# A change to a kernel

A Trainium2 kernel in Tile for eight cores. Each change is traced through the code before it is run; then its result is given, and at the end why.

## The inputs

From the reference program:

~~~python
D_MODEL = 1024
BATCH = 1
SEQ = 1024
DEPTH = 1
GRID_W = 64
D_MIX = 2 * D_MODEL
SSM_HEADS = 16
SSM_HEAD_DIM = 64
D_SSM = SSM_HEADS * SSM_HEAD_DIM
SSM_GROUPS = 2
HEADS_PER_GROUP = SSM_HEADS // SSM_GROUPS
D_STATE = 128
D_CONV = 5
CHUNK = 128
CONV_DIM = D_SSM + 2 * SSM_GROUPS * D_STATE
NA_HEADS = 16
NA_HEAD_DIM = 64
D_NA = NA_HEADS * NA_HEAD_DIM
NA_MAX_ROWS = 8
NA_COLS = 16
D_FF = 4 * D_MODEL
PROJ_DIM = D_SSM + CONV_DIM + 2 * SSM_HEADS + 3 * D_NA
EPS = 1e-5
kernel_name = "hymba_ssd_natten_sqrelu_block"
_drawn_inputs = setup_float32
def setup_float32(seed: int = 0) -> dict:
    key = jax.random.key(0)
    ks = jax.random.split(key, 20)
    f32 = jnp.float32
    L = DEPTH
    nrm = lambda k, shape, s: jax.random.normal(k, shape, f32) * s
    dt0 = jnp.exp(jax.random.uniform(ks[4], (L, 2, SSM_HEADS), f32, np.log(1e-3), np.log(1e-1)))
    dt_bias = dt0 + jnp.log(-jnp.expm1(-dt0))
    a_log = jnp.log(jax.random.uniform(ks[5], (L, 2, SSM_HEADS), f32, 1.0, 16.0))
    return {
        "x": jax.random.normal(ks[0], (BATCH, SEQ, D_MODEL), f32),
        "norm_mix_w": 1.0 + nrm(ks[1], (L, D_MODEL), 0.02),
        "w_in": nrm(ks[2], (L, D_MODEL, PROJ_DIM), D_MODEL ** -0.5),
        "conv_w": nrm(ks[3], (L, D_CONV, CONV_DIM), D_CONV ** -0.5),
        "conv_b": nrm(ks[6], (L, CONV_DIM), 0.02),
        "dt_bias_fwd": dt_bias[:, 0],
        "dt_bias_bwd": dt_bias[:, 1],
        "a_log_fwd": a_log[:, 0],
        "a_log_bwd": a_log[:, 1],
        "d_skip": 1.0 + nrm(ks[7], (L, SSM_HEADS), 0.02),
        "ssm_norm_w": 1.0 + nrm(ks[8], (L, D_SSM), 0.02),
        "q_norm_w": 1.0 + nrm(ks[9], (L, NA_HEAD_DIM), 0.02),
        "k_norm_w": 1.0 + nrm(ks[10], (L, NA_HEAD_DIM), 0.02),
        "rel_pos_bias": nrm(ks[11], (L, NA_HEADS, 2 * NA_MAX_ROWS - 1, 2 * NA_COLS - 1), 0.1),
        "w_out": nrm(ks[12], (L, D_MIX, D_MODEL), D_MIX ** -0.5),
        "norm_mlp_w": 1.0 + nrm(ks[13], (L, D_MODEL), 0.02),
        "w_mlp_in": nrm(ks[14], (L, D_MODEL, D_FF), D_MODEL ** -0.5),
        "w_mlp_out": nrm(ks[15], (L, D_FF, D_MODEL), D_FF ** -0.5),
    }
def setup_float32(seed=0):
    import zlib
    import numpy as np
    out = dict(_drawn_inputs(seed))
    spreads = {}
    factors = {'norm_mix_w': 2.885,
     'conv_b': 2.881,
     'd_skip': 8.0,
     'ssm_norm_w': 5.012,
     'q_norm_w': 8.0,
     'k_norm_w': 8.0,
     'rel_pos_bias': 6.867,
     'norm_mlp_w': 3.349}
    for name, (base, spread) in spreads.items():
        noise = np.random.default_rng([zlib.crc32(name.encode()), seed]).standard_normal(out[name].shape)
        drawn = base * np.exp(spread * noise) if base else spread * noise
        out[name] = __import__('jax').numpy.asarray(drawn.astype(out[name].dtype))
    for name, factor in factors.items():
        out[name] = (out[name] * factor).astype(out[name].dtype)
    return out
def setup_inputs():
    return {k: jnp.asarray(v).astype(jnp.bfloat16) for k, v in setup_float32(0).items()}
~~~

## The kernel

This version passes the check below. Parts that the changes do not touch are left out, as marked.

~~~python
from concourse import mybir, bass
F32, BF, H16 = mybir.dt.float32, mybir.dt.bfloat16, mybir.dt.float16
AF = mybir.ActivationFunctionType
OP = mybir.AluOpType
AX = mybir.AxisListType
EPS = 1e-5
CORES = ("core_a", "core_b", "hbm")
def input_shard_spec():
    return {
        "rel_pos_bias": (None, CORES, None, None),
        "dt_bias_fwd": (None, CORES),
        "dt_bias_bwd": (None, CORES),
# ... lines 13 to 16 left out
def kernel(tc, ins, outs):
    nc = tc.nc
    G = [list(range(8))]
# ... lines 20 to 22 left out
    with es:
        es.enter_context(nc.allow_non_contiguous_dma(reason="column slices of weights"))
        P0 = es.enter_context(tc.tile_pool(name="p0", bufs=1, side="left"))
        DR = es.enter_context(tc.tile_pool(name="dram", bufs=1, space=bass.MemoryType.DRAM))
        PS = es.enter_context(tc.psum_pool(name="ps", bufs=1))
        def pst(shape, dtype=F32, tag="g", bufs=3):
            return PS.tile(shape, dtype, tag=tag, bufs=bufs, name=tag)
        es1 = contextlib.ExitStack()
        P1 = es1.enter_context(tc.tile_pool(name="p1", bufs=1, side="left"))
# ... lines 32 to 34 left out
        PN = esn.enter_context(tc.tile_pool(name="pn", bufs=1, side="right"))
        es2 = contextlib.ExitStack()
        P2 = es2.enter_context(tc.tile_pool(name="p2", bufs=1, side="right"))
# ... lines 38 to 52 left out
        def load_w(s, base):
            n = 132 if s == "v" else 128
            w = P1.tile([128, 8, n], BF, name="w_" + s)
            dq.dma_start(out=w[:, :, 0:128],
                         in_=w_in_d[0, :, bass.ds(pid * 128 + base, 128)].rearrange("(k p) n -> p k n", p=128))
            wseg[s] = w
        load_w("xs", 1024)
# ... lines 60 to 71 left out
        dtb = P0.tile([128, 4], BF, name="dtb")
        alog = P0.tile([128, 4], BF, name="alog")
        dsk = P0.tile([128, 1], BF, name="dsk")
        for d, nm in enumerate(("fwd", "bwd")):
            dq.dma_start(out=dtb[:, 2 * d:2 * d + 2], in_=ins["dt_bias_" + nm][0, :].partition_broadcast(128))
            dq.dma_start(out=alog[:, 2 * d:2 * d + 2], in_=ins["a_log_" + nm][0, :].partition_broadcast(128))
# ... lines 78 to 81 left out
        for i, nm in enumerate(("q_norm_w", "k_norm_w")):
            dq.dma_start(out=rowsB[30 + i:31 + i, :].rearrange("o (r d) -> o r d", d=64),
                         in_=ins[nm][0:1, :].unsqueeze(1).to_broadcast([1, 2, 64]))
        load_w("k", 3616)
        load_w("q", 2592)
        wv = wseg["v"]
# ... lines 88 to 93 left out
        bcr = P2.tile([128, 8, 2, 128], BF, name="bcr")
        esb = contextlib.ExitStack()
        cb_ = esb.enter_context(tc.collective(replica_groups=G, shared_outs=[bcr[:]], sems=1))
        (sb_,) = cb_.sems
        def const(cmp, cm, pat, name):
            t = P0.tile([128, 128], BF, name=name)
            nc.gpsimd.memset(t[:], 1.0)
            nc.gpsimd.affine_select(out=t[:], in_=t[:], pattern=[[pat, 128]], compare_op=cmp, fill=0.0,
                                    base=0, channel_multiplier=cm)
            return t
        identb = const(OP.is_equal, 1, -1, "identb")
        nc.scalar.preload_act_table_set("silu_and_others")
# ... lines 106 to 112 left out
        hT = P1.tile([128, 8, 1028], H16, name="hT")
        nc.gpsimd.memset(hT[:, :, 0:2], 0.0)
        nc.gpsimd.memset(hT[:, :, 1026:1028], 0.0)
        gpid = nc.gpsimd.partition_id()
        nc.gpsimd.dma_start(out=zr[:, 64:994], in_=ins["rel_pos_bias"][0].rearrange("h a b -> (h a b)").unsqueeze(0))
        Tr = P1.tile([64, 15, 48], BF, name="Tr")
        nc.vector.memset(Tr[:], 0.0)
        sel = P1.tile([64, 4, 128], BF, name="sel")
        nc.vector.memset(sel[:], 0.0)
        sela = P1.tile([64, 128], BF, name="sela")
        nc.vector.memset(sela[:], 0.0)
        mcol = P1.tile([64, 3, 32], BF, name="mcol")
        nc.vector.memset(mcol[:], 0.0)
        mrow = P1.tile([64, 4, 11], BF, name="mrow")
        nc.vector.memset(mrow[:], 0.0)
        for ii in range(4):
            if ii:
                nc.vector.memset(mrow[:, ii, 0:ii], -1e30)
            if ii < 3:
                nc.vector.memset(mrow[:, ii, ii + 8:11], -1e30)
        tri_le = const(OP.is_ge, -1, 1, "tri_le")
        tri_ge = const(OP.is_ge, 1, -1, "tri_ge")
        ones = P0.tile([128, 128], BF, name="ones")
        nc.vector.memset(ones[:], 1.0)
# ... lines 137 to 142 left out
        one_t = P0.tile([128, 1], F32, name="one_t")
        nc.vector.memset(one_t[:], 1.0)
        u = P2.tile([128, 1028], BF, name="u")
# ... lines 146 to 150 left out
        def sumsq(t, eng):
            if eng == "a":
                junk = P1.tile([128, 1024], BF, tag="junka", bufs=1, name="junka")
                nc.scalar.activation(out=junk[:], in_=xt[t][:], func=AF.Square, accum_out=ss[:, t:t + 1])
            else:
                junk = P1.tile([128, 1024], BF, tag="junkv", bufs=1, name="junkv")
                nc.vector.tensor_tensor_reduce(out=junk[:], in0=xt[t][:], in1=xt[t][:], scale=1.0, scalar=0.0,
                                               op0=OP.mult, op1=OP.add, accum_out=ss[:, t:t + 1])
            nc.gpsimd.tensor_scalar(rs[:, t:t + 1], ss[:, t:t + 1], 1.0 / 1024, EPS, op0=OP.mult, op1=OP.add)
            nc.gpsimd.tensor_tensor(out=rs[:, t:t + 1], in0=rs[:, t:t + 1], in1=nhalf[:], op=OP.pow)
        def scale_h(t):
            nc.vector.tensor_scalar(hs[t][:], xt[t][:], rs[:, t:t + 1], None, op0=OP.mult)
        def transp(t, tps):
            tt = t % 4
            for k in range(8):
                nc.tensor.transpose(tps[k // 2][:, k % 2, tt * 128:tt * 128 + 128], hs[t][:, k * 128:k * 128 + 128], identh[:])
        def evac(half, tps):
            for k in (0, 4, 1, 5, 2, 6, 3, 7):
                dst = hT[:, k, 2 + half * 512:2 + half * 512 + 512]
                if k < 4:
                    nc.vector.tensor_scalar(dst, tps[k // 2][:, k % 2, :], pcA[:, k:k + 1], None, op0=OP.mult)
                else:
                    nc.scalar.activation(out=dst, in_=tps[k // 2][:, k % 2, :], func=AF.Copy, scale=pcA[:, k:k + 1])
        def proj(seg, half, tag="g", bufs=3):
            ps = pst([128, 512], tag=tag, bufs=bufs)
            for k in range(8):
                nc.tensor.matmul(ps[:], lhsT=wseg[seg][:, k, :], rhs=hT[:, k, 2 + half * 512:2 + half * 512 + 512],
                                 start=(k == 0), stop=(k == 7))
            return ps
        def tpbanks():
            return [pst([128, 2, 512], H16) for _ in range(3)] + [pst([128, 2, 512], H16, tag="pv", bufs=1)]
        tps = tpbanks()
# ... lines 183 to 185 left out
        transp(0, tps)
        sumsq(2, "a")
        scale_h(1)
        transp(1, tps)
        sumsq(3, "v")
        pA = pst([128, 8], BF, tag="pt", bufs=1)
        nc.tensor.transpose(pA[:], rowsA[0:8, :], identb[0:8, 0:8])
        pcA = P0.tile([128, 24], F32, name="pcA")
        scale_h(2)
        nc.vector.tensor_copy(pcA[:, 0:8], pA[:])
        transp(2, tps)
        scale_h(3)
        transp(3, tps)
        sumsq(4, "a")
# ... lines 200 to 219 stand in the diff
            nc.tensor.transpose(pB[:, 0:32], rowsB[:], identb[0:32, 0:32])
            nc.tensor.transpose(pB[:, 32:48], rowsC[:], identb[0:16, 0:16])
            nc.vector.tensor_copy(pcB[:], pB[:, 0:32])
            nc.vector.tensor_copy(pcA[:, 8:24], pB[:, 32:48])
        diags = P2.tile([128, 25, 128], BF, name="diags")
        def mkdiag(js, eng="v"):
            for j in js:
                if eng == "v":
                    nc.vector.tensor_scalar(diags[:, j, :], identb[:], pcB[:, 5 + j:6 + j], None, op0=OP.mult)
                else:
                    nc.scalar.activation(out=diags[:, j, :], in_=identb[:], func=AF.Copy, scale=pcB[:, 5 + j:6 + j])
        V = PN.tile([128, 4, 4, 128], BF, name="V")
        COL0 = (0, 8, 24, 32)
        dtr = P2.tile([128, 4, 8], F32, name="dtr")
        VT = []
        def vproj(half):
            ps = pst([128, 512], tag="s", bufs=3)
            for k in range(8):
                nc.tensor.matmul(ps[:], lhsT=wv[:, k, 0:128], rhs=hT[:, k, 2 + half * 512:2 + half * 512 + 512],
                                 start=(k == 0), stop=(k == 7))
            src = ps[:].rearrange("p (r c) -> p r c", c=64)
            for b in range(4):
                o = VT[b // 2][:, b % 2, 2 * half:2 * half + 2, :].rearrange("p a (r c) -> p (a r) c", c=32)
# ... lines 243 to 247 left out
        def vtok(b2):
            tp = pst([128, 8, 128], BF, tag="s", bufs=3)
            for i in range(8):
                nc.tensor.transpose(tp[:, i, :], VT[b2][:, i // 4, i % 4, :], identb[:])
            nc.vector.tensor_copy(V[:, 2 * b2:2 * b2 + 2, :, :].rearrange("p a b c -> p (a b) c"), tp[:])
        tps = tpbanks()
        scale_h(4)
        xsp0 = proj("xs", 0, "s", 3)
        sz = P2.tile([128, 1024], BF, name="sz")
        transp(4, tps)
        sumsq(6, "a")
        scale_h(5)
        transp(5, tps)
        sumsq(7, "v")
        sa = scr[:]
        for h in range(2):
            src = bass.AP(sa.tensor, sa.offset + 64 + h * 465 - 16, [[1, 16], [31, 15], [1, 48]])
            nc.gpsimd.dma_start(out=Tr[h * 32:h * 32 + 16, :, :], in_=src)
        scale_h(6)
        nc.vector.tensor_copy(u[:, 2:514], xsp0[:])
        transp(6, tps)
        scale_h(7)
        zp0 = proj("z", 0, "s", 3)
        transp(7, tps)
        nc.scalar.activation(out=sz[:, 0:512], in_=zp0[:], func=AF.Silu)
        evac(1, tps)
        VT += [P1.tile([128, 2, 4, 128], BF, tag="h", bufs=4, name="VT") for _ in range(2)]
        vproj(0)
        param_cols()
# ... lines 277 to 285 stand in the diff
        nc.vector.tensor_copy(u[:, 514:1026], xsp1[:])
        mkdiag(range(15, 25))
        for b2 in range(2):
            ps = pst([128, 2, 132])
            for b in range(2):
                s = 2 * b2 + b
                for k in range(8):
# ... lines 293 to 319 stand in the diff
        for s in range(4):
            for j in range(5):
                nc.tensor.matmul(cp[:, s, :], lhsT=diags[:, 5 + 4 * j + s, :], rhs=ubc[:, s, j:j + 128],
                                 start=(j == 0), stop=(j == 4))
        for s in range(4):
            isC, g = s // 2, s % 2
            nc.scalar.activation(out=bcs[:, 4 * g:4 * g + 4, isC, :], in_=cp[:, s, :].unsqueeze(1).to_broadcast([128, 4, 128]),
                                 func=AF.Silu, bias=pcB[:, 1 + s:2 + s])
        xsT = P2.tile([128, 1024], BF, name="xsT")
        for half in range(2):
            cp = pst([128, 512], tag="s", bufs=3)
            for j in range(5):
# ... lines 332 to 358 stand in the diff
        nc.vector.tensor_scalar(dskd[:], identb[:], dskf[:], None, op0=OP.mult)
        qw8 = P0.tile([128, 1], F32, name="qw8")
        nc.vector.tensor_scalar(qw8[:], pcB[:, 30:31], pcB[:, 31:32], 0.125, op0=OP.mult, op1=OP.mult)
        kT = PN.tile([128, 1024], H16, name="kT")
        def qk_norm(s, half, ps):
            sq = PN.tile([128, 512], BF, tag="sq", bufs=2, name="sq")
            nc.scalar.activation(out=sq[:], in_=ps[:], func=AF.Square)
            return sq
        def qk_fin(s, half, ps, sq):
            sps = pst([128, 512], tag="s", bufs=3)
            nc.tensor.matmul(sps[:], lhsT=bd[:], rhs=sq[:], start=True, stop=True)
            ln = PN.tile([128, 512], F32, tag="sb", bufs=2, name="ln")
            nc.scalar.activation(out=sps[:], in_=sps[:], func=AF.Ln, scale=1.0 / 64, bias=eps_t[:])
            nc.scalar.activation(out=ln[:], in_=sps[:], func=AF.Exp, scale=-0.5)
            if s == "k":
                nc.vector.scalar_tensor_tensor(out=kT[:, half * 512:half * 512 + 512], in0=ps[:], scalar=qw8[:],
                                               in1=ln[:], op0=OP.mult, op1=OP.mult)
            else:
                for h in range(2):
                    r = slice(h * 64, h * 64 + 64)
                    for ah in range(2):
                        cs = slice(256 * ah, 256 * ah + 256)
                        nc.vector.tensor_tensor(
# ... lines 382 to 402 stand in the diff
            for c in range(8):
                src = xsT[:, c * 128:c * 128 + 128] if s == "xs" else bcr[:, c, 0, :]
                nc.tensor.transpose(tp[:, c, :], src, identb[:])
# ... lines 406 to 438 stand in the diff
        def state_unit(d, g4):
            order = list(range(8)) if d == 0 else list(range(7, -1, -1))
            ps = pst([128, 4, 128])
            for n4 in range(4):
                if g4 * 4 + n4 < 7:
                    c = order[g4 * 4 + n4]
                    nc.tensor.matmul(ps[:, n4, :], lhsT=tok["B"][:, c, :], rhs=xdec[:, c, d, :], start=True, stop=True)
            for n4 in range(4):
                idx = g4 * 4 + n4
                if idx == 7:
                    continue
                c, cn = order[idx], order[idx + 1]
                for h in range(2):
                    hh = slice(h * 64, h * 64 + 64)
                    nc.vector.scalar_tensor_tensor(out=Hs[:, cn, d, hh], in0=Hs[:, c, d, hh],
                                                   scalar=cd[:, 2 * d + h, c:c + 1], in1=ps[:, n4, hh],
                                                   op0=OP.mult, op1=OP.add)
# ... lines 456 to 462 stand in the diff
            nc.tensor.matmul(yp[:], lhsT=dskd[:], rhs=xsT[:, hf * 512:hf * 512 + 512], start=True, stop=False,
                             skip_group_check=True)
            for h in range(2):
# ... lines 466 to 474 stand in the diff
                                    in1=sz[:, hf * 512:hf * 512 + 512].rearrange("p (a b) -> p a b", b=128), op=OP.mult)
        s_na = P0.tile([128, 8, 128], BF, name="s_na")
        s_naf = s_na[:].rearrange("p a b -> p (a b)")
        st = {}
        R0, NR, ER = (0, 0, 4, 8), (8, 11, 11, 8), (4, 0, 0, 0)
        prs = [PN.tile([128, 384], H16, name="pr%d" % i) for i in range(3)]
        for p_ in prs:
            nc.gpsimd.memset(p_[:, 352:384], 0.0)
        def na_scores(i):
            a, b = divmod(i, 4)
            n = NR[a] * 32
            bt = (0, 1, 1, 2)[b]
            S = pst([128, 384], tag="s", bufs=3)
# ... lines 488 to 490 left out
            tab = TB[:, bt, :, :] if a in (1, 2) else TU[:, bt, ER[a]:ER[a] + 8, :]
            nm = PN.tile([128, 1], F32, tag="nm", bufs=4, name="nm")
            nc.vector.tensor_tensor_reduce(out=S[:, 0:n], in0=S[:, 0:n], in1=tab.rearrange("p a b -> p (a b)"), scale=-1.0,
                                           scalar=3e38, op0=OP.add, op1=OP.min, accum_out=nm[:])
            st[i] = [S, nm]
        def na_exp(i):
# ... lines 497 to 499 left out
            sm = PN.tile([128, 1], F32, tag="sm", bufs=4, name="sm")
            nc.scalar.activation(out=pr[:, 0:n], in_=sb[:, 0:n], func=AF.Exp, scale=-1.0, bias=nm[:], accum_out=sm[:])
            st[i] = [pr, sm]
        def na_diag(i):
            pr, sm = st[i]
            ri = PN.tile([128, 1], F32, tag="ri", bufs=4, name="ri")
            nc.vector.reciprocal(ri[:], sm[:])
            dg = PN.tile([128, 128], H16, tag="dg", bufs=3, name="dg")
            nc.vector.tensor_scalar(dg[:], identh[:], ri[:], None, op0=OP.mult)
            st[i] = [pr, dg]
        def na_pt(i):
            pr, dg = st[i]
            nk = (2, 3, 3, 2)[i // 4]
            pt = pst([128, 3, 128], tag="pt", bufs=1)
            for kk in range(nk):
                nc.tensor.matmul(pt[:, kk, :], lhsT=pr[:, kk * 128:kk * 128 + 128], rhs=dg[:], start=True, stop=True)
            pts = PN.tile([128, 3, 128], H16, tag="pts", bufs=2, name="pts")
            nc.scalar.copy(pts[:, 0:nk, :], pt[:, 0:nk, :])
            st[i] = pts
        def na_pv(i):
            a, b = divmod(i, 4)
            if b == 0:
                st["pv"] = pst([128, 4, 128], tag="pv", bufs=1)
            pv, pts = st["pv"], st[i]
            nk = (2, 3, 3, 2)[a]
            for kk in range(nk):
                nc.tensor.matmul(pv[:, b, :], lhsT=V[:, b, R0[a] // 4 + kk, :], rhs=pts[:, kk, :],
                                 start=(kk == 0), stop=(kk == nk - 1))
            if b == 3:
                for h in range(2):
                    r = slice(h * 64, h * 64 + 64)
                    nc.vector.tensor_copy(s_naf[r, a * 256:a * 256 + 256].rearrange("p (r b c) -> p b r c", b=4, c=16),
                                          pv[r, :, h * 64:h * 64 + 64].rearrange("p b (r c) -> p b r c", c=16))
        def na_step(n, fill=()):
            if n + 3 < 16:
                na_scores(n + 3)
            if n + 2 < 16 and n + 2 >= 0:
                na_diag(n + 2)
            if 0 <= n + 1 < 16:
                na_pt(n + 1)
            for f in fill:
                f()
            if n + 3 < 16:
# ... lines 543 to 564 stand in the diff
        for k in range(8):
            nc.sync.dma_start(out=w1[k][:], in_=ins["w_mlp_in"][0, 128 * k:128 * k + 128, :])
# ... lines 567 to 583 stand in the diff
        r_ss = P0.tile([128, 8, 128], BF, name="r_ss")
# ... lines 585 to 591 stand in the diff
        w2 = [W2.tile([128, 4, 1024], BF, name="w2_%d" % q) for q in range(8)]
        gate = DR.tile([2, 16], BF, name="gate")
        def load_w2(qs):
            for q in qs:
                nc.sync.dma_start(out=w2[q][:],
                                  in_=ins["w_mlp_out"][0, 512 * q:512 * q + 512, :].rearrange("(k p) n -> p k n", p=128))
        P3 = es.enter_context(tc.tile_pool(name="p3", bufs=1, side="left", reuse_waits="tile"))
        with esy:
            i1 = cc.remote_dma_broadcast_einops(r_ss[:], s_ss[:], remote_sem=s1, rearrange="R p S f -> S p R f")
# ... lines 601 to 613 stand in the diff
                for r in range(4):
                    nc.tensor.matmul(gp[:, g, :], lhsT=ones[:], rhs=sqs[:, 4 * g + r, :], start=(r == 0), stop=(r == 3))
            gr = P3.tile([128, 2, 128], F32, name="gr")
            nc.scalar.activation(out=gr[:], in_=gp[:], func=AF.Ln, scale=1.0 / 512, bias=eps_t[:])
            grb = P3.tile([128, 2, 128], BF, name="grb")
# ... lines 619 to 634 stand in the diff
            i0 = cc.remote_dma_broadcast_einops(r_na[:], s_na[:], remote_sem=s0, rearrange="R p S f -> S p R f")
            cc.wait_inc(s0, i0, acquire=[r_na[:]])
            nc.sync.dma_start(out=gate[1:2, :], in_=r_na[0:1, 0, 0:16])
            load_w2(range(2, 8))
            P3b = es.enter_context(tc.tile_pool(name="p3b", bufs=1, side="left", reuse_waits="tile"))
            x2 = P3b.tile([128, 1024], F32, name="x2")
            x2b = P3b.tile([128, 1024], BF, name="x2b")
            s2_ = P3b.tile([128, 2], F32, name="s2_")
            h2T = P3b.tile([128, 8, 128], BF, name="h2T")
            def na_out(ch):
                cs = slice(ch * 512, ch * 512 + 512)
                for r in range(8):
                    nc.tensor.matmul(op_[ch][:], lhsT=r_na[:, r, :], rhs=wo[:, 8 + r, cs], start=False, stop=(r == 7))
                nc.vector.tensor_tensor(out=x2b[:, cs], in0=op_[ch][:], in1=xrow[:, cs], op=OP.add)
            def x2_transp(ch):
                for q in range(2):
                    tp = pst([128, 2, 128], BF, tag="s", bufs=3)
# ... lines 652 to 654 left out
                    for kk in range(2):
                        k = ch * 4 + q * 2 + kk
                        if q == 0:
                            nc.vector.tensor_scalar(h2T[:, k, :], tp[:, kk, :], pcA[:, 8 + k:9 + k], None, op0=OP.mult)
                        else:
                            nc.scalar.activation(out=h2T[:, k, :], in_=tp[:, kk, :], func=AF.Copy, scale=pcA[:, 8 + k:9 + k])
# ... lines 661 to 664 left out
            for ch in range(2):
                cs = slice(ch * 512, ch * 512 + 512)
                nc.vector.tensor_tensor(out=x2[:, cs], in0=op_[ch][:], in1=xrow[:, cs], op=OP.add)
# ... lines 668 to 670 left out
            nc.vector.tensor_tensor(out=rs2[:], in0=s2_[:, 0:1], in1=s2_[:, 1:2], op=OP.add)
            nc.vector.tensor_scalar(rs2[:], rs2[:], 1.0 / 1024, EPS, op0=OP.mult, op1=OP.add)
            nc.vector.reciprocal(rs2[:], rs2[:])
        es0.close()
        P4 = es.enter_context(tc.tile_pool(name="p4", bufs=1, side="right", reuse_waits="tile"))
        gat = [P4.tile([128, 8, n], BF, name="gat%d" % i) for i, n in enumerate((384, 256, 256, 128))]
        uT = P4.tile([128, 32, 128], BF, name="uT")
        for m4 in range(8):
            ps = pst([128, 4, 128])
            for mm in range(4):
                m = m4 * 4 + mm
                for k in range(8):
                    nc.tensor.matmul(ps[:, mm, :], lhsT=w1[k][:, m * 128:m * 128 + 128], rhs=h2T[:, k, :],
                                     start=(k == 0), stop=(k == 7))
            rl = P4.tile([128, 4, 128], F32, tag="rl", bufs=2, name="rl")
            nc.scalar.activation(out=rl[:], in_=ps[:], func=AF.Relu)
            nc.vector.tensor_tensor(out=uT[:, m4 * 4:m4 * 4 + 4, :], in0=rl[:], in1=rl[:], op=OP.mult)
        pieces = ((0, 384), (384, 256), (640, 256), (896, 128))
        with tc.collective(replica_groups=G, shared_outs=[g[:] for g in gat], sems=4) as cc:
            for (c0, n), g, sem in zip(pieces, gat, cc.sems):
                cs = slice(c0, c0 + n)
                ps = pst([128, n])
                for m in range(32):
                    nc.tensor.matmul(ps[:], lhsT=uT[:, m, :], rhs=w2[m // 4][:, m % 4, cs], start=(m == 0), stop=(m == 31))
                ob = P4.tile([128, n], BF, name="ob%d" % c0)
                nc.vector.scalar_tensor_tensor(out=ob[:], in0=ps[:], scalar=rs2[:], in1=x2[:, cs],
                                               op0=OP.mult, op1=OP.add)
                inc = cc.remote_dma_broadcast_einops(g[:], ob[:], remote_sem=sem, repeat="R p f -> S p R f")
                cc.wait_inc(sem, inc, acquire=[g[:]])
                nc.sync.dma_start(out=outs[0][0].rearrange("(r p) d -> p r d", p=128)[:, :, cs], in_=g[:])
        mfront.close()
~~~

## The check

Each version is built for the chip and then run in the instruction-level simulator with its race detector on. The run must end, and the outputs must be finite and agree with the reference within bounds. A version can fail by a data race, a semaphore race, a deadlock, NaN or inf, wrong values, a read of memory that it has not written, or a refusal by the build. The simulator fills memory that was never written with NaN and refuses most reads of bytes that still belong to an earlier tile. Tile gives a tile its slot at its first write; tiles of one tag take their slots in the order in which the code first writes them, while other ready work may be reordered; a deadlock over slots is found when the kernel is built. The race detector takes semaphore waits and drains, with what follows from them, as order. Queue order serves between TensorE's matmuls and transposes, except in the row-tile case below; on another engine it does not order a compute instruction's write after an earlier compute instruction's read, whatever the distance. It also counts as data races, when nothing orders them, two engines on one PSUM bank and 32-partition quadrant, reads included; two matmuls from different row tiles of one tiling mode into one bank and quadrant; and two Pool instructions in which different Q7 cores both read or both write the same 16 partitions, the cores being counted from each operand's start partition. A wait on an engine's compute instruction covers its earlier compute instructions. Most reads of SBUF or PSUM bytes last written under another tensor's name are refused, padding included.

## Change 1, to the kernel above

~~~diff
--- before.py
+++ after.py
@@ -200,20 +200,6 @@
         sumsq(5, "a")
         evac(0, tps)
         nc.gpsimd.dma_start(out=scr[:], in_=zr[:])
-        def asel(ap, pat, op, fill, base, cm):
-            nc.gpsimd.affine_select(out=ap, in_=ap, pattern=pat, compare_op=op, fill=fill, base=base, channel_multiplier=cm)
-        for h in range(2):
-            r = slice(h * 32, h * 32 + 16)
-            asel(sel[r], [[-16, 4], [1, 128]], OP.not_equal, 1.0, -15 - 64 * h, 1)
-            asel(sela[r, h * 64:h * 64 + 64], [[0, 4], [1, 16]], OP.not_equal, 1.0, -15, 1)
-            asel(mcol[r, 0, :], [[1, 32]], OP.is_ge, -1e30, -7, 1)
-            asel(mcol[r, 0, 16:32], [[-1, 16]], OP.is_ge, -1e30, 6, -1)
-            asel(mcol[r, 1, :], [[1, 32]], OP.is_ge, -1e30, -15, 1)
-            asel(mcol[r, 1, :], [[-1, 32]], OP.is_ge, -1e30, 30, -1)
-            asel(mcol[r, 2, 0:16], [[1, 16]], OP.is_ge, -1e30, -23, 1)
-            asel(mcol[r, 2, :], [[-1, 32]], OP.is_ge, -1e30, 38, -1)
-        gt = const(OP.is_gt, 1, -1, "gt")
-        lt = const(OP.is_gt, -1, 1, "lt")
         pcB = P0.tile([128, 32], F32, name="pcB")
         def param_cols():
             pB = pst([128, 48], BF, tag="pt", bufs=1)
@@ -277,9 +263,43 @@
         mkdiag(range(0, 5))
         for d in range(2):
             nc.gpsimd.tensor_copy(wv[:, :, 128 + 2 * d:130 + 2 * d], wbc[:, :, bass.ds(gpid * 2 + 512 + 16 * d, 2)])
+        def small(name, dtype=F32, n=8):
+            return P2.tile([128, 4, n], dtype, name=name)
+        nz, e1, l1, dt_, ea = small("nz"), small("e1"), small("l1"), small("dt_"), P2.tile([128, 4], F32, name="ea")
+        loga, dec, cd, dd = small("loga", BF), small("dec"), small("cd"), small("dd")
+        ebase = P2.tile([128, 4], F32, name="ebase")
+        nc.gpsimd.memset(ebase[:], 2.718281828459045)
+        nc.gpsimd.tensor_copy(ea[:], alog[:])
+        nc.gpsimd.tensor_tensor(out=ea[:], in0=ebase[:], in1=ea[:], op=OP.pow)
+        dps = pst([128, 8, 4])
+        for c in range(8):
+            for k in range(8):
+                nc.tensor.matmul(dps[:, c, :], lhsT=hT[:, k, 2 + c * 128:2 + c * 128 + 128], rhs=wv[:, k, 128:132],
+                                 start=(k == 0), stop=(k == 7))
+        nc.vector.tensor_tensor(out=dtr[:], in0=dps[:].rearrange("p c j -> p j c"),
+                                in1=dtb[:].unsqueeze(2).to_broadcast([128, 4, 8]), op=OP.add)
+        nc.vector.scalar_tensor_tensor(out=nz[:], in0=dtr[:], scalar=-1.0, in1=dtr[:], op0=OP.mult, op1=OP.min)
+        def asel(ap, pat, op, fill, base, cm):
+            nc.gpsimd.affine_select(out=ap, in_=ap, pattern=pat, compare_op=op, fill=fill, base=base, channel_multiplier=cm)
+        for h in range(2):
+            r = slice(h * 32, h * 32 + 16)
+            asel(sel[r], [[-16, 4], [1, 128]], OP.not_equal, 1.0, -15 - 64 * h, 1)
+            asel(sela[r, h * 64:h * 64 + 64], [[0, 4], [1, 16]], OP.not_equal, 1.0, -15, 1)
+            asel(mcol[r, 0, :], [[1, 32]], OP.is_ge, -1e30, -7, 1)
+            asel(mcol[r, 0, 16:32], [[-1, 16]], OP.is_ge, -1e30, 6, -1)
+            asel(mcol[r, 1, :], [[1, 32]], OP.is_ge, -1e30, -15, 1)
+            asel(mcol[r, 1, :], [[-1, 32]], OP.is_ge, -1e30, 30, -1)
+            asel(mcol[r, 2, 0:16], [[1, 16]], OP.is_ge, -1e30, -23, 1)
+            asel(mcol[r, 2, :], [[-1, 32]], OP.is_ge, -1e30, 38, -1)
+        gt = const(OP.is_gt, 1, -1, "gt")
+        lt = const(OP.is_gt, -1, 1, "lt")
         qbd = PN.tile([128, 4, 4, 2, 64], H16, name="qbd")
         nc.gpsimd.memset(qbd[:], 0.0)
         mkdiag(range(5, 15), "a")
+        nc.scalar.preload_act_table_set("natural_log_exp_and_others")
+        nc.scalar.activation(out=e1[:], in_=nz[:], func=AF.Exp)
+        nc.scalar.activation(out=l1[:], in_=e1[:], func=AF.Ln, bias=one_t[:])
+        nc.scalar.preload_act_table_set("silu_and_others")
         ppid = nc.tensor.partition_id()
         ubc = P2.tile([128, 4, 132], BF, name="ubc")
         xsp1 = proj("xs", 1, "s", 3)
@@ -293,27 +313,49 @@
                     nc.tensor.matmul(ps[:, b, :], lhsT=wbc[:, k, s * 128:s * 128 + 128], rhs=hT[:, k, bass.ds(ppid * 128, 132)],
                                      start=(k == 0), stop=(k == 7))
             nc.vector.tensor_copy(ubc[:, 2 * b2:2 * b2 + 2, :], ps[:])
+        nc.vector.scalar_tensor_tensor(out=dt_[:], in0=dtr[:], scalar=0.0, in1=l1[:], op0=OP.max, op1=OP.add)
+        nc.vector.scalar_tensor_tensor(out=loga[:], in0=dt_[:], scalar=-1.0,
+                                       in1=ea[:].unsqueeze(2).to_broadcast([128, 4, 8]), op0=OP.mult, op1=OP.mult)
+        triA = P2.tile([128, 4, 128], BF, name="triA")
+        oneA = P2.tile([128, 4, 128], BF, name="oneA")
+        for j in range(4):
+            nc.vector.tensor_scalar(triA[:, j, :], (gt, lt)[j // 2][:], ea[:, j:j + 1], -1.0, op0=OP.mult, op1=OP.mult)
+            nc.vector.tensor_scalar(oneA[:, j, :], ones[:], ea[:, j:j + 1], -1.0, op0=OP.mult, op1=OP.mult)
+        R, Ed = [], []
+        Wd = [P2.tile([128, 8, 128], BF, name="W%d" % h) for h in range(2)]
+        Dt = [P2.tile([128, 8, 128], BF, name="Dt%d" % h) for h in range(2)]
+        def mk_R(j):
+            r = P2.tile([128, 8, 128], BF, name="R%d" % j)
+            nc.gpsimd.tensor_tensor(out=r[:], in0=dt_[:, j, :].unsqueeze(2).to_broadcast([128, 8, 128]),
+                                    in1=(tri_le, tri_ge)[j // 2][:].unsqueeze(1).to_broadcast([128, 8, 128]), op=OP.mult)
+            R.append(r)
+            Ed.append(P2.tile([128, 8, 128], BF, name="E%d" % j))
+        def mk_Dt(h):
+            nc.gpsimd.tensor_tensor(out=Dt[h][:], in0=R[h][:], in1=R[2 + h][:], op=OP.add)
         zp1 = proj("z", 1, "s", 3)
         nc.scalar.activation(out=sz[:, 512:1024], in_=zp1[:], func=AF.Silu)
         TU = PN.tile([128, 3, 12, 32], BF, name="TU")
         TB = PN.tile([128, 3, 11, 32], BF, name="TB")
-        mr = PN.tile([128, 11], F32, name="mr")
+        mr = PN.tile([128, 107], F32, name="mr")
         def bias_table():
-            mp = pst([128, 11], tag="pt", bufs=1)
+            mp = pst([128, 107], tag="pt", bufs=1)
             for ii in range(4):
-                nc.tensor.matmul(mp[:], lhsT=sel[:, ii, :], rhs=mrow[:, ii, :], start=(ii == 0), stop=(ii == 3))
+                nc.tensor.matmul(mp[:, 0:11], lhsT=sel[:, ii, :], rhs=mrow[:, ii, :], start=(ii == 0), stop=(ii == 3))
+            nc.tensor.matmul(mp[:, 11:107], lhsT=sela[:], rhs=mcol[:].rearrange("p a b -> p (a b)"), start=True, stop=True)
             nc.vector.tensor_copy(mr[:], mp[:])
+            for uu in range(2):
+                tps = pst([128, 6, 48], tag="s", bufs=3)
+                for ii in range(4):
+                    nc.tensor.matmul(tps[:], lhsT=sel[:, ii, :], rhs=Tr[:, 3 - ii + 6 * uu:9 - ii + 6 * uu, :],
+                                     start=(ii == 0), stop=(ii == 3))
+                for bt in range(3):
+                    off = 16 - 8 * bt
+                    nc.vector.tensor_tensor(out=TU[:, bt, 6 * uu:6 * uu + 6, :], in0=tps[:, :, off:off + 32],
+                                            in1=mr[:, 11 + 32 * bt:43 + 32 * bt].unsqueeze(1).to_broadcast([128, 6, 32]),
+                                            op=OP.add)
             for bt in range(3):
-                tps = pst([128, 12, 32], tag="s", bufs=3)
-                off = 16 - 8 * bt
-                for ii in range(4):
-                    nc.tensor.matmul(tps[:], lhsT=sel[:, ii, :], rhs=Tr[:, 3 - ii:15 - ii, off:off + 32],
-                                     start=(ii == 0), stop=False)
-                nc.tensor.matmul(tps[:], lhsT=sela[:], rhs=mcol[:, bt, :].unsqueeze(1).to_broadcast([64, 12, 32]),
-                                 start=False, stop=True)
-                nc.vector.tensor_copy(TU[:, bt, :, :], tps[:])
                 nc.gpsimd.tensor_tensor(out=TB[:, bt, :, :], in0=TU[:, bt, 0:11, :],
-                                        in1=mr[:].unsqueeze(2).to_broadcast([128, 11, 32]), op=OP.add)
+                                        in1=mr[:, 0:11].unsqueeze(2).to_broadcast([128, 11, 32]), op=OP.add)
         bias_table()
         bcs = P2.tile([128, 8, 2, 128], BF, name="bcs")
         cp = pst([128, 4, 128])
@@ -332,27 +374,11 @@
                 nc.tensor.matmul(cp[:], lhsT=diags[:, j, :], rhs=u[:, half * 512 + j:half * 512 + j + 512],
                                  start=(j == 0), stop=(j == 4))
             nc.scalar.activation(out=xsT[:, half * 512:half * 512 + 512], in_=cp[:], func=AF.Silu, bias=pcB[:, 0:1])
-        dps = pst([128, 8, 4])
-        for c in range(8):
-            for k in range(8):
-                nc.tensor.matmul(dps[:, c, :], lhsT=hT[:, k, 2 + c * 128:2 + c * 128 + 128], rhs=wv[:, k, 128:132],
-                                 start=(k == 0), stop=(k == 7))
-        nc.vector.tensor_tensor(out=dtr[:], in0=dps[:].rearrange("p c j -> p j c"),
-                                in1=dtb[:].unsqueeze(2).to_broadcast([128, 4, 8]), op=OP.add)
+        for j in range(4):
+            mk_R(j)
         vproj(1)
+        nc.scalar.preload_act_table_set("natural_log_exp_and_others")
         incb = cb_.remote_dma_broadcast_einops(bcr[:], bcs[:], remote_sem=sb_, rearrange="R p S i f -> S p R i f")
-        def small(name, dtype=F32, n=8):
-            return P2.tile([128, 4, n], dtype, name=name)
-        nz, e1, l1, dt_, ea = small("nz"), small("e1"), small("l1"), small("dt_"), P2.tile([128, 4], F32, name="ea")
-        loga, dec, cd = small("loga", BF), small("dec"), small("cd")
-        nc.scalar.preload_act_table_set("natural_log_exp_and_others")
-        nc.scalar.activation(out=ea[:], in_=alog[:], func=AF.Exp)
-        nc.vector.scalar_tensor_tensor(out=nz[:], in0=dtr[:], scalar=-1.0, in1=dtr[:], op0=OP.mult, op1=OP.min)
-        nc.scalar.activation(out=e1[:], in_=nz[:], func=AF.Exp)
-        nc.scalar.activation(out=l1[:], in_=e1[:], func=AF.Ln, bias=one_t[:])
-        nc.vector.scalar_tensor_tensor(out=dt_[:], in0=dtr[:], scalar=0.0, in1=l1[:], op0=OP.max, op1=OP.add)
-        nc.vector.scalar_tensor_tensor(out=loga[:], in0=dt_[:], scalar=-1.0,
-                                       in1=ea[:].unsqueeze(2).to_broadcast([128, 4, 8]), op0=OP.mult, op1=OP.mult)
         dskf = P0.tile([128, 1], F32, name="dskf")
         nc.vector.tensor_copy(dskf[:], dsk[:])
         dskd = P0.tile([128, 128], BF, name="dskd")
@@ -382,21 +408,16 @@
                             out=qbd[r, 2 * half + ah, :, h, :].rearrange("p b (r c) -> p r b c", c=16),
                             in0=ps[r, cs].rearrange("p (r b c) -> p r b c", b=4, c=16),
                             in1=ln[r, cs].rearrange("p (r b c) -> p r b c", b=4, c=16), op=OP.mult)
-        R, Wd, Ed = [], [], []
-        for j in range(4):
-            tri = (tri_le, tri_ge)[j // 2]
-            r = P2.tile([128, 8, 128], BF, name="R%d" % j)
-            nc.gpsimd.tensor_tensor(out=r[:], in0=loga[:, j, :].unsqueeze(2).to_broadcast([128, 8, 128]),
-                                    in1=tri[:].unsqueeze(1).to_broadcast([128, 8, 128]), op=OP.mult)
-            R.append(r)
-            Wd.append(P2.tile([128, 8, 128], BF, name="W%d" % j))
-            Ed.append(P2.tile([128, 8, 128], BF, name="E%d" % j))
-        def seg_unit(j, hf):
-            m = (gt, lt)[j // 2]
-            for lh, o in ((m, Wd[j]), (ones, Ed[j])):
-                ps = pst([128, 4, 128])
-                nc.tensor.matmul(ps[:], lhsT=lh[:], rhs=R[j][:, hf * 4:hf * 4 + 4, :], start=True, stop=True)
-                nc.scalar.activation(out=o[:, hf * 4:hf * 4 + 4, :], in_=ps[:], func=AF.Exp)
+        def seg_unit(h, hf, tag="g", bufs=3):
+            ps = pst([128, 4, 128], tag=tag, bufs=bufs)
+            for d in range(2):
+                nc.tensor.matmul(ps[:], lhsT=triA[:, 2 * d + h, :], rhs=R[2 * d + h][:, hf * 4:hf * 4 + 4, :],
+                                 start=(d == 0), stop=(d == 1))
+            nc.scalar.activation(out=Wd[h][:, hf * 4:hf * 4 + 4, :], in_=ps[:], func=AF.Exp)
+        def e_unit(j, hf, tag="g", bufs=3):
+            ps = pst([128, 4, 128], tag=tag, bufs=bufs)
+            nc.tensor.matmul(ps[:], lhsT=oneA[:, j, :], rhs=R[j][:, hf * 4:hf * 4 + 4, :], start=True, stop=True)
+            nc.scalar.activation(out=Ed[j][:, hf * 4:hf * 4 + 4, :], in_=ps[:], func=AF.Exp)
         tok = {}
         def tok_unit(s):
             tp = pst([128, 8, 128], BF)
@@ -406,33 +427,27 @@
             o = P2.tile([128, 8, 128], BF, name="tok_" + s)
             nc.scalar.copy(o[:], tp[:])
             tok[s] = o
-        xdt = P2.tile([128, 8, 2, 128], BF, name="xdt")
         xdec = P2.tile([128, 8, 2, 128], BF, name="xdec")
         def decay_unit():
-            ps = pst([128, 2, 4, 8])
+            ps = pst([128, 2, 4, 8], tag="pt", bufs=1)
             for d, m in enumerate((gt, lt)):
                 nc.tensor.matmul(ps[:, 0, 2 * d:2 * d + 2, :], lhsT=m[:], rhs=loga[:, 2 * d:2 * d + 2, :], start=True, stop=True)
             nc.tensor.matmul(ps[:, 1, :, :], lhsT=ones[:], rhs=loga[:], start=True, stop=True)
             nc.scalar.activation(out=dec[:], in_=ps[:, 0, :, :], func=AF.Exp)
             nc.scalar.activation(out=cd[:], in_=ps[:, 1, :, :], func=AF.Exp)
-        def xdt_unit():
-            for d in range(2):
-                for h in range(2):
-                    j = 2 * d + h
-                    o = xdt[:, :, d, h * 64:h * 64 + 64]
-                    nc.vector.tensor_tensor(out=o, in0=tok["xs"][:, :, h * 64:h * 64 + 64],
-                                            in1=dt_[:, j, :].unsqueeze(2).to_broadcast([128, 8, 64]), op=OP.mult)
-                    nc.gpsimd.tensor_tensor(out=xdec[:, :, d, h * 64:h * 64 + 64], in0=o,
-                                            in1=dec[:, j, :].unsqueeze(2).to_broadcast([128, 8, 64]), op=OP.mult)
-        CB = [P2.tile([128, 8, 128], BF, name="CB%d" % d) for d in range(2)]
+            nc.vector.tensor_tensor(out=dd[:], in0=dec[:], in1=dt_[:], op=OP.mult)
+        def xdec_unit(d):
+            for h in range(2):
+                nc.gpsimd.tensor_tensor(out=xdec[:, :, d, h * 64:h * 64 + 64], in0=tok["xs"][:, :, h * 64:h * 64 + 64],
+                                        in1=dd[:, 2 * d + h, :].unsqueeze(2).to_broadcast([128, 8, 64]), op=OP.mult)
         def cb_unit(hf):
             ps = pst([128, 4, 128])
             for c4 in range(4):
                 c = hf * 4 + c4
                 nc.tensor.matmul(ps[:, c4, :], lhsT=bcr[:, c, 0, :], rhs=bcr[:, c, 1, :], start=True, stop=True)
-            for d, tri in enumerate((tri_le, tri_ge)):
-                nc.vector.tensor_tensor(out=CB[d][:, hf * 4:hf * 4 + 4, :], in0=ps[:],
-                                        in1=tri[:].unsqueeze(1).to_broadcast([128, 4, 128]), op=OP.mult)
+            for h in range(2):
+                nc.vector.tensor_tensor(out=Dt[h][:, hf * 4:hf * 4 + 4, :], in0=ps[:],
+                                        in1=Dt[h][:, hf * 4:hf * 4 + 4, :], op=OP.mult)
         Hs = P2.tile([128, 8, 2, 128], BF, name="Hs")
         nc.vector.memset(Hs[:, 0, 0, :], 0.0)
         nc.vector.memset(Hs[:, 7, 1, :], 0.0)
@@ -456,7 +471,7 @@
         def cs_unit(j, eng):
             eng.tensor_tensor(out=Ed[j][:], in0=Ed[j][:], in1=bcr[:, :, 1, :], op=OP.mult)
         def m_unit(j, eng=nc.vector):
-            eng.tensor_tensor(out=Wd[j][:], in0=Wd[j][:], in1=CB[j // 2][:], op=OP.mult)
+            eng.tensor_tensor(out=Wd[j][:], in0=Wd[j][:], in1=Dt[j][:], op=OP.mult)
         s_ss = P0.tile([128, 8, 128], BF, name="s_ss")
         def y_unit(hf):
             yp = pst([128, 4, 128])
@@ -466,9 +481,9 @@
                 hh = slice(h * 64, h * 64 + 64)
                 for c4 in range(4):
                     c = hf * 4 + c4
+                    nc.tensor.matmul(yp[hh, c4, :], lhsT=tok["xs"][:, c, hh], rhs=Wd[h][:, c, :],
+                                     start=False, stop=False, skip_group_check=True)
                     for d in range(2):
-                        nc.tensor.matmul(yp[hh, c4, :], lhsT=xdt[:, c, d, hh], rhs=Wd[2 * d + h][:, c, :],
-                                         start=False, stop=False, skip_group_check=True)
                         nc.tensor.matmul(yp[hh, c4, :], lhsT=Hs[:, c, d, hh], rhs=Ed[2 * d + h][:, c, :],
                                          start=False, stop=(d == 1), skip_group_check=True)
             nc.vector.tensor_tensor(out=s_ss[:, hf * 4:hf * 4 + 4, :], in0=yp[:],
@@ -543,22 +558,31 @@
                 na_exp(n + 3)
             if n >= 0:
                 na_pv(n)
-        prev = None
-        for idx, (s, half) in enumerate((("k", 0), ("q", 0), ("k", 1), ("q", 1))):
-            ps = proj(s, half)
-            cur = (s, half, ps, qk_norm(s, half, ps))
-            if idx == 0:
-                tok_unit("xs")
-                decay_unit()
-            if prev:
-                qk_fin(*prev)
-            prev = cur
-            if idx == 1:
-                xdt_unit()
+        def qk_proj(s_, half):
+            ps = proj(s_, half)
+            return s_, half, ps, qk_norm(s_, half, ps)
+        for h in range(2):
+            mk_Dt(h)
+        k0 = qk_proj("k", 0)
+        e_unit(0, 0, "pv", 1)
+        q0 = qk_proj("q", 0)
+        qk_fin(*k0)
+        e_unit(0, 1, "pv", 1)
+        tok_unit("xs")
+        decay_unit()
+        qk_fin(*q0)
+        xdec_unit(0)
+        xdec_unit(1)
+        k1 = qk_proj("k", 1)
+        vtok(0)
+        e_unit(2, 0, "pv", 1)
         na_step(-3)
-        vtok(0)
-        qk_fin(*prev)
+        q1 = qk_proj("q", 1)
+        qk_fin(*k1)
+        e_unit(2, 1, "pv", 1)
         vtok(1)
+        cs_unit(0, nc.gpsimd)
+        cs_unit(2, nc.gpsimd)
         es1.close()
         W1B = es.enter_context(tc.tile_pool(name="w1b", bufs=1, side="left", reuse_waits="tile"))
         w1 = [W1B.tile([128, 4096], BF, name="w1_%d" % k) for k in range(8)]
@@ -567,17 +591,16 @@
         cb_.wait_inc(sb_, incb, acquire=[bcr[:]])
         esb.close()
         fills = [
-            [lambda: tok_unit("B"), lambda: cb_unit(0)],
-            [lambda: seg_unit(0, 0), lambda: cb_unit(1)],
-            [lambda: seg_unit(0, 1), lambda: state_unit(0, 0), lambda: cs_unit(0, nc.gpsimd)],
-            [lambda: seg_unit(2, 0), lambda: m_unit(0)],
-            [lambda: seg_unit(2, 1), lambda: state_unit(1, 0), lambda: cs_unit(2, nc.gpsimd)],
-            [lambda: seg_unit(1, 0), lambda: m_unit(2)],
-            [lambda: seg_unit(1, 1), lambda: state_unit(0, 1), lambda: cs_unit(1, nc.gpsimd)],
-            [lambda: seg_unit(3, 0), lambda: m_unit(1, nc.gpsimd)],
-            [lambda: seg_unit(3, 1), lambda: state_unit(1, 1), lambda: cs_unit(3, nc.gpsimd)],
-            [lambda: m_unit(3)],
-            [lambda: y_unit(0)],
+            [lambda: tok_unit("B"), lambda: cb_unit(0), lambda: qk_fin(*q1)],
+            [lambda: e_unit(1, 0), lambda: cb_unit(1)],
+            [lambda: e_unit(1, 1), lambda: state_unit(0, 0), lambda: cs_unit(1, nc.gpsimd)],
+            [lambda: e_unit(3, 0), lambda: state_unit(1, 0)],
+            [lambda: e_unit(3, 1), lambda: state_unit(0, 1), lambda: cs_unit(3, nc.gpsimd)],
+            [lambda: seg_unit(0, 0), lambda: state_unit(1, 1)],
+            [lambda: seg_unit(0, 1)],
+            [lambda: seg_unit(1, 0), lambda: m_unit(0)],
+            [lambda: seg_unit(1, 1)],
+            [lambda: m_unit(1), lambda: y_unit(0)],
             [lambda: y_unit(1)],
         ]
         r_na = P0.tile([128, 8, 128], BF, name="r_na")
@@ -585,7 +608,7 @@
         esy = contextlib.ExitStack()
         cc = esy.enter_context(tc.collective(replica_groups=G, shared_outs=[r_na[:], r_ss[:]], sems=2))
         s0, s1 = cc.sems
-        for n in range(-2, 10):
+        for n in range(-2, 9):
             na_step(n, fills[n + 2])
         es2.close()
         W2 = es.enter_context(tc.tile_pool(name="w2", bufs=1, side="left", reuse_waits="tile"))
@@ -601,13 +624,11 @@
             cc.wait_inc(s1, i1, acquire=[r_ss[:]])
             nc.sync.dma_start(out=gate[0:1, :], in_=r_ss[0:1, 0, 0:16])
             load_w2(range(0, 2))
+            na_step(9)
             na_step(10)
+            na_step(11)
             sqs = P3.tile([128, 8, 128], BF, tag="sqs", bufs=1, name="sqs")
-            nc.gpsimd.tensor_tensor(out=sqs[:], in0=r_ss[:], in1=r_ss[:], op=OP.mult)
-            gw = P3.tile([128, 8, 128], BF, name="gw")
-            for r in range(8):
-                nc.gpsimd.tensor_scalar(gw[:, r, :], r_ss[:, r, :], pcA[:, 16 + r:17 + r], None, op0=OP.mult)
-            na_step(11)
+            nc.vector.tensor_tensor(out=sqs[:], in0=r_ss[:], in1=r_ss[:], op=OP.mult)
             na_step(12)
             gp = pst([128, 2, 128])
             for g in range(2):
@@ -619,16 +640,19 @@
             nc.scalar.activation(out=grb[:], in_=gr[:], func=AF.Exp, scale=-0.5)
             na_step(13)
             gn = P3.tile([128, 8, 128], BF, name="gn")
-            for g in range(2):
-                nc.vector.tensor_tensor(out=gn[:, 4 * g:4 * g + 4, :], in0=gw[:, 4 * g:4 * g + 4, :],
-                                        in1=grb[:, g, :].unsqueeze(1).to_broadcast([128, 4, 128]), op=OP.mult)
+            def mk_gn(rs_):
+                for r in rs_:
+                    nc.vector.scalar_tensor_tensor(out=gn[:, r, :], in0=r_ss[:, r, :], scalar=pcA[:, 16 + r:17 + r],
+                                                   in1=grb[:, r // 4, :], op0=OP.mult, op1=OP.mult)
             na_step(14)
+            mk_gn(range(0, 4))
             op_ = [pst([128, 512]) for _ in range(2)]
             def ss_out(ch):
                 for r in range(8):
                     nc.tensor.matmul(op_[ch][:], lhsT=gn[:, r, :], rhs=wo[:, r, ch * 512:ch * 512 + 512],
                                      start=(r == 0), stop=False)
             na_step(15)
+            mk_gn(range(4, 8))
             ss_out(0)
             ss_out(1)
             esn.close()
~~~

### Trace

1. Hunks in order.
   - Hunk 1 removes `asel`, the `sel/sela/mcol` fills, `gt` and `lt`.
   - Hunk 2 puts them back later. It moves `small`, `dps` (tag g), `dtr`, `nz`, `e1`, `l1` forward and forms `ea` with a Pool `pow`.
   - Hunk 3 moves `dt_`, `loga`, adds `triA`, `oneA`, `Dt`, `mk_R`, `mk_Dt`, and rebuilds `bias_table` with `mr`/`mp` of 107 columns.
   - Hunk 4 deletes the old dt block and calls `mk_R` four times before `vproj(1)`.
   - Hunk 5 redefines `seg_unit(h, hf)` and adds `e_unit` (tags g or pv).
   - Hunk 6 drops `xdt` and `CB`, adds `dd`, `xdec_unit`, and multiplies `Dt` in `cb_unit`; decay goes to tag pt.
   - Hunks 7 and 8 change `m_unit` and `y_unit`.
   - Hunk 9 reorders the q/k projections and calls `cs_unit(0)`, `cs_unit(2)` before `es1.close()`.
   - Hunk 10 is a new `fills` of 11 entries; hunk 11 loops `range(-2, 9)`.
   - Hunks 12 and 13 remove `gw`, move `sqs` to Vector and add `mk_gn`.

2. Hunks 1 and 2: does anything read `sel`, `gt` or `lt` before the new place? The first readers are `triA` and `bias_table()`, both in hunk 3, after the fills. `dps` reads `wv[:, :, 128:132]`; the two `nc.gpsimd.tensor_copy(wv[:, :, 128 + 2 * d:130 + 2 * d], ...)` stand above it and write columns 128 to 131. `ebase` is memset and `ea` copied from `alog` before the `pow`, so the result is e to the power `alog`. All operands are in SBUF, as Pool requires. `dps` holds 32 fp32 in one bank; each c finishes its eight matmuls before the next `start`, and a start clears bits, not data.

3. Hunk 3, `bias_table`. `mp[:, 0:11]` runs ii = 0..3 with start and stop, then `mp[:, 11:107]` has one matmul with both. The Trainium skill's PSUM page states that the first-matmul flag clears the bank's written bits but leaves the data; group one is already closed, so its sums survive. For uu = 0, ii = 0 the rows are `Tr[:, 3:9]`; for uu = 1, ii = 0 they are 9:15, and for ii = 3, 6:12. All lie within 15. The tile is 6 x 48 = 288 fp32, inside a bank. bt = 0 takes columns 16:48, bt = 2 takes 0:32. `mr[:, 11:43]`, 43:75 and 75:107 are the three column masks. `TU` gets rows 0:6 and 6:12 before `TB` reads 0:11.

4. The algebra. Is one `Wd[h]` for two directions right? `R[j]` is now dt times the triangle and `triA` is minus `ea` times gt or lt. At (s, t) with t > s the forward product sums the log decays over s < k <= t, while the backward one sums over an empty set; for t < s it is the reverse; at t = s both are 0. So the exponential of the sum is the needed decay in each half. `Dt[h]` = `R[h] + R[2+h]` gives forward dt for t >= s plus backward dt for t <= s, both on the diagonal. `cb_unit` multiplies it by CB, `m_unit` by `Wd`, and `y_unit` uses unscaled `tok["xs"]`. The total equals the old four terms. `e_unit` with `oneA` gives the cumulative sums as before, and `dd = dec * dt_` replaces dt then dec in `xdec`.

5. Space: P2 loses `xdt` (4096 bytes), two `CB` (4096) and two W tiles (4096), and gains two `Dt` (4096), `triA` and `oneA` (2048) and under 200 bytes more. It shrinks. `mr` in PN grows by 384 bytes, and P3 loses `gw`.

6. PSUM slots in hunk 9. Tag g, three slots: k0, q0, `tok_unit("xs")`, k1, q1. k0 is freed by `qk_fin(*k0)` before the tok copy is needed, and q0's `qk_fin` comes before k1. q1 stays open to `fills[0]`, with tok B and `cb_unit(0)` filling the other two; neither depends on q1, so `qk_fin(*q1)` follows without a circle. Tag pv carries four `e_unit` tiles, each freed by its Exp, before `na_pv(0)`. The s tag has at most one S tile pending when sps is asked for. Nothing locks on the printed order.

7. Does attention read q1 or k1 too soon? `na_scores(0)` at `na_step(-3)` has a = 0, eight rows, which lie in half 0. a = 1 first comes at n = 1 and needs k1, finished before the fills. a = 2 (i = 8) comes at n = 5, after `qk_fin(*q1)` at n = -2. The order serves.

8. Hunk 9, the two early calls. `cs_unit(0, nc.gpsimd)` executes `eng.tensor_tensor(out=Ed[j][:], in0=Ed[j][:], in1=bcr[:, :, 1, :], op=OP.mult)`. `Ed[0]` and `Ed[2]` are filled by both halves of `e_unit`, so in0 is in order. Who writes `bcr`? Only the broadcast `incb = cb_.remote_dma_broadcast_einops(bcr[:], bcs[:], remote_sem=sb_, ...)`, from all eight cores; each core's slice `bcr[:, R]` comes from core R. When are those bytes known to be in? The only printed line is `cb_.wait_inc(sb_, incb, acquire=[bcr[:]])`. It stands after `es1.close()`, the W1B pool and the `w1` loads, thus after both calls.

9. Could some earlier wait order them? Between the broadcast and the calls stand `dskf`, `dskd`, the qk units, `vtok` and `na_step(-3)`; none touches `sb_`. Waiting for the local core's send would cover its own sources, not the arrival of slices written by the seven other cores. In the old fills every reader of `bcr` (`tok_unit("B")`, `cb_unit`, `cs_unit`) came behind the wait; here two came out in front of it. Could the wait move up in the schedule? It acquires `bcr`, and a read traced ahead of it is an earlier access, so the tracking would, if anything, put the wait after the read. The DMA page of the Trainium skill states that only the full semaphore count shows that data has landed. Pool has seen no such count here.

10. What does this look like in a run? The broadcast is issued well before, with projections and exponentials between, so the bytes may be there in the simulated timing; or they may still be unwritten and hold NaN. Either way, eight remote writes and a Pool read of `bcr[:, :, 1, :]` have nothing between them. The race exists on every schedule; the unwritten read needs late arrival.

11. Remaining places. `fills` has 11 entries and n = -2..8 indexes 0..10. `m_unit(0)` at entry 7 follows `seg_unit(0, 0)`, `(0, 1)` and both `cb_unit`; `m_unit(1)` at entry 9 follows `seg_unit(1, 1)`. `cs_unit(1)` and `(3)` come behind the wait. na_steps 9 to 15 each occur once. `mk_gn` reads `grb[:, r // 4, :]` written before `na_step(13)`, and all eight slices precede `ss_out(0)`.

12. Weighing: the algebra, slots and space hold. The early `cs_unit` reads are the one fault, certain in order though not in timing. The forecast is a data race on `bcr` between the incoming remote writes and the Pool reads; a read of unwritten memory, or NaN, is the nearest alternative should the bytes arrive late.

Verdict before the run: it fails with a data race (chance of passing: 5 in 100).

### Result

The version failed with a data race.

~~~text
concourse.bass_interp.WorkerRaceCondition: Worker process crashed during simulation: 4 (exit code 1), 5 (exit code 1), 8 (exit code 1)
Worker 4 raised bass_rust.RaceCondition: Multi-core race on bcr_178: prior op issued by core 4, current op issued by core 3 (detected on core 3)
READ(bcr_178) without proper synchronization with prior op WRITE(bcr_178) that updates collective_0_88 to 2, but this READ only waited on collective_0_88 >= 0.
Prior Instruction I-762 :  PL RemoteDMABroadcastHostgenTriggerAnt wait:S[monotonic_255]>=R[Pool_monotonic_255_cnt] out=[dt.bfloat16@bcr_178_set:[[2048, 128], [1, 2048]]] in=[dt.bfloat16@bcs_695_set:[[2048, 128], [1, 2048]]] contiguous_bytes=512 remote_sem=101 remote_sem_name=collective_0_88 local_sem_update=SyncUpdate(sync_type='semaphore', id=129, ant_name='DMAHOSTGEN1_88', update_mode='sem-add-imm', update_value=16, update_reg=None) src_stride_d=512 src_stride_i=262144 src_stride_j=0 dst_stride_s=512 dst_stride_i=262144 dst_stride_j=0 dim_i=128 dim_j=1 dst_shared=False cce=0 cce_dtype=0 repl [cut]
Current Instruction I-909 :  PL TensorTensor wait:S[DMAHOSTGEN1_88]>=16 out=[dt.bfloat16@E0_738_set:[[1024, 128], [1, 1024]]] in=[dt.bfloat16@E0_738_set:[[1024, 128], [1, 1024]], dt.bfloat16@bcr_178_set+128:[[2048, 128], [256, 8], [1, 128]]] op=AluOpType.mult  update:S[Pool_88]++1 layer=timed_kernel
Prior Instruction Traceback:
File "kernel.py", line 381, in kernel
incb = cb_.remote_dma_broadcast_einops(bcr[:], bcs[:], remote_sem=sb_, rearrange="R p S i f -> S p R i f")
~~~

## Trying a fix

Step 8 found it. I-762 is core 4's broadcast, raising collective_0_88 to 2; I-909 is core 3's multiply into `E0`, `cs_unit(0)`, requiring only 0. `cs_unit(2)` makes the same slip. Both need `bcr` acquired first, so both calls move behind `wait_inc`.

~~~diff
--- before.py
+++ after.py
@@ -582,6 +582,4 @@
         e_unit(2, 1, "pv", 1)
         vtok(1)
-        cs_unit(0, nc.gpsimd)
-        cs_unit(2, nc.gpsimd)
         es1.close()
         W1B = es.enter_context(tc.tile_pool(name="w1b", bufs=1, side="left", reuse_waits="tile"))
@@ -591,4 +589,6 @@
         cb_.wait_inc(sb_, incb, acquire=[bcr[:]])
         esb.close()
+        cs_unit(0, nc.gpsimd)
+        cs_unit(2, nc.gpsimd)
         fills = [
             [lambda: tok_unit("B"), lambda: cb_unit(0), lambda: qk_fin(*q1)],
~~~

Every printed read of `bcr` now follows the acquire, so each waits for all eight senders. Both halves of `Ed[0]` and `Ed[2]` are still complete before the multiplies, and `y_unit` still follows them. No tile or PSUM slot is added, and the Pool send is traced before the new wait. The remaining risk is a second fault hidden by the race, in the rewritten algebra, the left-out lines or the SBUF space; steps 3 to 7 make that less likely. Chance of passing: 87 in 100.

The patched version passed the check.

The patched version passed in the simulator, which confirms the order on `bcr`; it was not run on a chip. The patch cures the fault: both reads now wait for the full count. It gives up only the two calls' place ahead of `es1.close()` and the `w1` loads; they still stand before `fills`. Moving the declaration above the two calls instead should order the same reads. The rewritten algebra was not tested alone.

## Why change 1 failed

The settled rule on `wait_inc` decides it: the line executes nothing and makes this core's later accesses of the acquired buffer wait for the count, so a read written before it does not wait for that count. Each of the eight senders adds 2, 16 in all.

In the kernel before the change, every `cs_unit` call sat in `fills`, behind the declaration.

A chip could be harmed too: nothing makes the early read wait for another core's write, and the DMA page says only the full count shows that data has landed. Stale `bcr` bytes could enter `Ed[0]`; not run.

The trace in hindsight. The forecast was right, and by the real cause. Step 8 decided it by placing the one printed wait "after both calls". Step 9 also foresaw that a wait on the local send would not cover the other cores' slices; the message shows I-909 waiting for `DMAHOSTGEN1_88`, the send's local semaphore, to reach 16, and for `collective_0_88` only to reach 0.

One loosely worded step: step 9, "put the wait after the read"; the `wait_inc` here places no wait of its own, and binds later accesses, not earlier ones.

Step 10's late-arrival branch (unwritten bytes, NaN) was not observed, and the patched order closes it. Step 7 leans on score matmuls that were left out. The pass of the patched version agrees, for the simulator, with what steps 2 to 7 and 11 say of algebra, slots and space, without testing any hunk alone.

To carry over. When a change moves a reader of a buffer filled by a remote broadcast, check that the buffer's `wait_inc` with `acquire=` is written before that reader, since reads written earlier do not wait and the local send's semaphore does not cover other cores' slices.
